# A change to a kernel

A Trainium2 kernel in raw Bass. Each change is traced through the code before it is run; then its result is given, and at the end why.

## The inputs

From the reference program:

~~~python
D_MODEL = 1024
BATCH = 1
SEQ = 512
DEPTH = 2
DEC_BATCH = 8
DEC_SEQ = 16
PAST_LEN = 1024
CHUNK = 64
N_EVEN = (DEPTH + 1) // 2
N_ODD = DEPTH // 2
H_A = 4
DK_A = 64
DV_A = 128
R_A = 16
GATE_NORM_A = 16.0
A_QK = H_A * DK_A
A_V = H_A * DV_A
H_B = 8
D_B = 64
B_W = H_B * D_B
BAND_CHUNKS = 8
WIN_B = BAND_CHUNKS * CHUNK
MAX_REL = 128
H_C = 16
D_C = 64
C_W = H_C * D_C
Q_BLOCK = 128
FOX_BIAS_INIT = 2.0
D_FF = 2816
EPS = 1e-6
E_IN = 2 * A_QK + 2 * A_V + R_A + 3 * B_W
O_IN = 3 * C_W + H_C
kernel_name = "hybrid_streaming_gla_band_fox_macaron"
_drawn_inputs = setup_inputs
def setup_inputs(seed: int = 0) -> dict:
    key = jax.random.key(seed)
    ks = iter(jax.random.split(key, 32))
    def nrm(shape, scale):
        return jax.random.normal(next(ks), shape, jnp.float32) * scale
    lb = min(WIN_B, PAST_LEN)
    return {
        "x_prompt": nrm((BATCH, SEQ, D_MODEL), 1.0),
        "x_sample": nrm((DEC_BATCH, DEC_SEQ, D_MODEL), 1.0),
        "state_gla": nrm((N_EVEN, DEC_BATCH, H_A, DK_A, DV_A), 0.5),
        "cache_band_k": nrm((N_EVEN, DEC_BATCH, lb, H_B, D_B), 1.0),
        "cache_band_v": nrm((N_EVEN, DEC_BATCH, lb, H_B, D_B), 1.0),
        "cache_fox_k": nrm((N_ODD, DEC_BATCH, PAST_LEN, H_C, D_C), 1.0),
        "cache_fox_v": nrm((N_ODD, DEC_BATCH, PAST_LEN, H_C, D_C), 1.0),
        "cache_fox_logf": jax.nn.log_sigmoid(FOX_BIAS_INIT + nrm((N_ODD, DEC_BATCH, PAST_LEN, H_C), 1.0)),
        "norm_g": 1.0 + nrm((DEPTH, 3, D_MODEL), 0.05),
        "ffn_w_gu": nrm((DEPTH, 2, D_MODEL, 2 * D_FF), D_MODEL ** -0.5),
        "ffn_w_down": nrm((DEPTH, 2, D_FF, D_MODEL), D_FF ** -0.5),
        "even_w_in": nrm((N_EVEN, D_MODEL, E_IN), D_MODEL ** -0.5),
        "gla_w_alpha_up": nrm((N_EVEN, R_A, A_QK), R_A ** -0.5),
        "gla_b_alpha": nrm((N_EVEN, A_QK), 0.1),
        "gla_norm_g": 1.0 + nrm((N_EVEN, DV_A), 0.05),
        "band_rel_bias": nrm((N_EVEN, H_B, 2 * MAX_REL + 1), 0.5),
        "even_w_out": nrm((N_EVEN, A_V + B_W, D_MODEL), (A_V + B_W) ** -0.5),
        "odd_w_in": nrm((N_ODD, D_MODEL, O_IN), D_MODEL ** -0.5),
        "fox_b_f": FOX_BIAS_INIT + nrm((N_ODD, H_C), 0.1),
        "odd_w_out": nrm((N_ODD, C_W, D_MODEL), C_W ** -0.5),
        "final_norm_g": 1.0 + nrm((D_MODEL,), 0.05),
    }
def setup_inputs(seed=0):
    import zlib
    import numpy as np
    out = dict(_drawn_inputs(seed))
    spreads = {}
    factors = {}
    for name, (base, spread) in spreads.items():
        noise = np.random.default_rng([zlib.crc32(name.encode()), seed]).standard_normal(out[name].shape)
        drawn = base * np.exp(spread * noise) if base else spread * noise
        out[name] = __import__('jax').numpy.asarray(drawn.astype(out[name].dtype))
    for name, factor in factors.items():
        out[name] = (out[name] * factor).astype(out[name].dtype)
    return out
~~~

## The kernel

This version passes the check below. Parts that the changes do not touch are left out, as marked.

~~~python
import numpy as np
import concourse.bass as bass
from concourse import mybir
from contextlib import ExitStack
F32 = mybir.dt.float32
F32R = mybir.dt.float32r
BF16 = mybir.dt.bfloat16
I32 = mybir.dt.int32
ALU = mybir.AluOpType
ACT = mybir.ActivationFunctionType
P = 128
D_MODEL, SEQ, DEC_BATCH, DEC_SEQ, PAST = 1024, 512, 8, 16, 1024
T = SEQ + DEC_BATCH * DEC_SEQ
TT = T // P
# ... lines 15 to 17 left out
FF_A = 12
FF_B = D_FF // P - FF_A
CHUNK, WIN = 64, 512
H_A, DK, DV = 4, 64, 128
# ... lines 22 to 49 left out
def trunk_program(nc, ins, outs):
# ... lines 51 to 62 left out
    def place(name, shape, dt, at):
        return nc.alloc_sbuf_tensor_at(name, shape, dt, offset=at)
# ... lines 65 to 84 left out
    ident = const("ident", [P, P])
    ones = const("ones", [P, P])
    mean_model = const("mean_model", [P, 1])
    mean_head = const("mean_head", [P, 1])
    gains = const("gains", [P, (NORMS + 1) * KT])
    keep16 = const("keep16", [P, P])
# ... lines 91 to 96 left out
    rs = [const(f"rs{i}", [P, 20]) for i in range(4)]
# ... lines 98 to 108 left out
    keep64 = const("keep64", [P, P])
    own_rows = const("own_rows", [P, DEC_BATCH])
    w_alpha = const("w_alpha", [R_A + 1, H_A * DK])
    head_gain = const("head_gain", [P, 1])
    chunk_last = const("chunk_last", [P, 2, 16])
    at_e = (c_at[0] + 63) // 64 * 64
    end = nc.sbuf_usable_end
    tile_b = T * 4
    inv_rms = place("inv_rms", [P, T], F32, at_e + 7 * tile_b)
    qa = place("qa", [P, 2, T], F32, at_h)
    ka = place("ka", [P, 2, T], F32, at_h + 2 * tile_b)
    ag = place("ag", [P, 4, T], F32, at_h + 4 * tile_b)
    va = place("va", [P, TT, 512], F32, at_h + 8 * tile_b)
    qb = place("qb", [P, 4, T], F32, at_h + 12 * tile_b)
    kb = place("kb", [P, 4, T], F32, at_h + 16 * tile_b)
    vb = place("vb", [P, TT, 512], F32, at_h + 20 * tile_b)
    ls_tmp = place("ls_tmp", [P, TT * 256], F32, at_g)
    decay = place("decay", [P, 2, T], F32, at_g)
    o_head = place("o_head", [P, H_A, T], F32, at_g)
# ... lines 128 to 137 stand in the diff
    att = place("att", [P, TT, 512], F32, at_xn)
    k_own = place("k_own", [P, DEC_BATCH, 256], F32, at_xn + 10240)
    s_hist = place("s_hist", [P, 9, 2, P], F32, at_xn + 18432)
    k_tok = place("k_tok", [P, TT, 256], F32, at_g + 2 * tile_b)
    s_dec = place("s_dec", [P, DEC_BATCH, 2, P], F32, at_xn + 32768)
    RING = 5
    kv_ring = [place(f"kv_ring{r}", [P, 4, 512], F32, at_w + r * SLAB * 4) for r in range(RING)]
    p_s = place("p_s", [P, 2, 2, SEQ], F32, at_w + RING * SLAB * 4)
    def attention_tiles(tag, at_prompt, at_sample, cols):
        t = {}
        t["p_bias"] = place(tag + "_p_bias", [P, 2, 2, SEQ], F32, at_prompt)
        t["p_pt"] = place(tag + "_p_pt", [P, 2, 2, SEQ], F32, at_prompt + 8192)
        t["s_pt"] = place(tag + "_s_pt", [P, cols], F32, at_prompt + 16384)
        assert at_prompt + 16384 + cols * 4 <= end
        t["s_s"] = [place(f"{tag}_s_s{u}", [P, cols], F32, at_sample + u * cols * 4) for u in range(2)]
# ... lines 153 to 156 left out
    band_tiles = attention_tiles("band", at_e, at_g, WIN + P)
    fox_tiles = attention_tiles("fox", at_dead, at_g, PAST + P)
    qc = place("qc", [P, KT, T], F32, at_hid[1])
    kc = place("kc", [P, KT, T], F32, at_hid[1] + KT * tile_b)
    vc = place("vc", [P, TT, D_MODEL], F32, at_hid[1] + 2 * KT * tile_b)
    clf = place("clf", [P, 8, P], F32, at_e)
    after_w = place("after_w", [P, 1024], F32, at_e + 4096)
    c_after = place("c_after", [P, 1024], F32, at_e + 8192)
    upto_w = place("upto_w", [P, SEQ], F32, at_e + 12288)
    lf_tok = place("lf_tok", [P, TT, H_C], F32, at_e + 14336)
    logit = place("logit", [H_C, T], F32, at_g)
    lf = place("lf", [H_C, T], F32, at_g + tile_b)
    lf_tmp = place("lf_tmp", [H_C, T], F32, at_g + 2 * tile_b)
    neg_f = place("neg_f", [H_C, T], F32, at_g + 3 * tile_b)
    ps = ctx.enter_context(nc.psum_tensor("ps", [P, 8, 512], F32))
    def unit_ap(u):
        return ps[:, 2 * u:2 * u + 2, 0:HALF]
    def flat(bank, n, cols):
        return ps[:, bank:bank + n, :].rearrange("p b c -> p (b c)")[:, 0:cols]
# ... lines 176 to 198 left out
    rs_step, diag_done = sem("rs_step"), sem("diag_done")
# ... lines 200 to 208 left out
    def load_slabs(sp, ph, kind, first, count, n0, fresh=0, given=0):
# ... lines 210 to 213 left out
        for s in range(given, fresh):
            src, width = slab_src(ph, kind, first + s)
            sp.dma_start(w_raw[:, (n0 + s) % 2, 0:width], src).then_inc(raw_loaded[(n0 + s) % 2], 16)
        with sp.Fori(fresh // 2, count // 2) as i:
            for u in range(2):
                one(first + 2 * i + u, n0 + 2 * i + u, (n0 + u) % 2)
# ... lines 220 to 224 left out
    def hi_next(i, step, u, n0, units_before, cols=SLAB):
# ... lines 226 to 229 left out
        nc.scalar.activation(w_hi[:, slot, 0:cols], w_raw[:, slot, 0:cols], ACT.Copy).then_inc(hi_done, 1)
    def lo_next(pool, n, slot, cols=SLAB):
        pool.wait_ge(hi_done, n + 1)
        nc.gpsimd.tensor_tensor(out=w_lo[:, slot, 0:cols], in0=w_raw[:, slot, 0:cols],
                                in1=w_hi[:, slot, 0:cols].bitcast(F32),
                                op=ALU.subtract).then_inc(lo_done, 1)
    def mm_tile(unit, slot, tile0, kts, a_hi, a_lo, before_k=None):
        last = None
        for k in range(kts):
# ... lines 239 to 242 left out
            for t, (w_part, a_part) in enumerate(terms):
                for half in range(2):
                    last = nc.tensor.matmul(ps[:, 2 * unit + half, 0:HALF], w_part[:, slot, w:w + P],
# ... lines 246 to 250 left out
    RS_OPS = 2 + 3 * 3
    def rs_chain(dve, src, c0, cols, done0):
        ms, y, a, b = (t[:, c0:c0 + cols] for t in rs)
        nc.vector.tensor_scalar(out=ms, in0=src, scalar1=EPS, scalar2=None, op0=ALU.add).then_inc(rs_step, 1)
        dve.wait_ge(rs_step, done0 + 1)
        nc.vector.tensor_scalar(out=y.bitcast(I32), in0=ms.bitcast(I32), scalar1=-0.5, scalar2=RSQRT_SEED,
                                op0=ALU.mult, op1=ALU.add).then_inc(rs_step, 1)
        n = done0 + 2
        for _ in range(3):
            dve.wait_ge(rs_step, n)
            nc.vector.tensor_tensor(out=a, in0=y, in1=y, op=ALU.mult).then_inc(rs_step, 1)
            dve.wait_ge(rs_step, n + 1)
            nc.vector.scalar_tensor_tensor(out=b, in0=a, scalar=-0.5, in1=ms, op0=ALU.mult,
                                           op1=ALU.mult).then_inc(rs_step, 1)
            dve.wait_ge(rs_step, n + 2)
            nc.vector.scalar_tensor_tensor(out=y, in0=b, scalar=1.5, in1=y, op0=ALU.add,
                                           op1=ALU.mult).then_inc(rs_step, 1)
            n += 3
    RS_NORM0 = {}
    at = 0
    for r in range(NORMS + 1):
        RS_NORM0[r] = at
# ... lines 273 to 279 stand in the diff
        DIAG0[r] = at
        at += TT
        if r < len(PLAN) and PLAN[r]["kind"] == "even":
            DIAG0["gla"] = at
            at += TT * H_A
    def norm_stats(pe, r, q0):
# ... lines 286 to 290 left out
        bank = 2 * ((q0 + 1) % 4)
        for tt in range(TT):
            last = nc.tensor.matmul(ps[:, bank, tt:tt + 1], sq_sum[:, tt * P:(tt + 1) * P], mean_model[:, :],
                                    start=True, stop=True)
        last.then_inc(stats_ready, 1)
    def norm_spread(pe, r, q0):
        pe.wait_ge(diag_done, DIAG0[r] + TT)
        bank = 2 * ((q0 + 1) % 4)
        for tt in range(TT):
            last = nc.tensor.matmul(flat(bank, 2, T)[:, tt * P:(tt + 1) * P], ones[:, :],
                                    gate[:, 0, tt * P:(tt + 1) * P], start=True, stop=True)
        last.then_inc(unit_ready, 1)
    def norm_dve(dve, r, q0):
        bank = 2 * ((q0 + 1) % 4)
        dve.wait_ge(stats_ready, r + 1)
        rs_chain(dve, ps[:, bank, 0:TT], 0, TT, RS_NORM0[r])
        dve.wait_ge(rs_step, RS_NORM0[r] + RS_OPS)
        for tt in range(TT):
            nc.vector.tensor_scalar(out=gate[:, 0, tt * P:(tt + 1) * P], in0=ident[:, :],
                                    scalar1=rs[1][:, tt:tt + 1], scalar2=None,
                                    op0=ALU.mult).then_inc(diag_done, 1)
# ... lines 312 to 314 left out
        nc.vector.tensor_copy(inv_rms[:, :], flat(bank, 2, T)).then_inc(unit_free, 1)
        dve.wait_ge(unit_free, q0 + 1)
    def final_norm(dve, q0):
        norm_dve(dve, NORMS, q0)
        dve.wait_ge(unit_ready, q0 + 1)
        for k in range(KT):
            nc.vector.scalar_tensor_tensor(out=y_out[:, k, :], in0=x_res[:, k, :],
                                           scalar=gains[:, NORMS * KT + k:NORMS * KT + k + 1],
                                           in1=flat(2 * ((q0 + 1) % 4), 2, T), op0=ALU.mult,
                                           op1=ALU.mult).then_inc(y_done, 1)
    def split_dve(dve, r, m, k0, side):
        hi, lo = xn[side]
        g_col = gains[:, r * KT + m:r * KT + m + 1] if isinstance(m, int) else gains[:, bass.ds(m + r * KT, 1)]
        nc.vector.tensor_scalar(out=row_of(hi, m), in0=row_of(x_res, m), scalar1=g_col, scalar2=None,
                                op0=ALU.mult).then_inc(xn_hi_done, 1)
        dve.wait_ge(xn_hi_done, m + (k0 + 1))
        nc.vector.scalar_tensor_tensor(out=row_of(lo, m), in0=row_of(x_res, m), scalar=g_col,
                                       in1=row_of(hi, m).bitcast(F32), op0=ALU.mult,
                                       op1=ALU.subtract).then_inc(xn_lo_done, 1)
    def add_dve(dve, m, q, u, coef):
        dve.wait_ge(unit_ready, q + 1)
        nc.vector.scalar_tensor_tensor(out=tile_of(x_res, m), in0=unit_ap(u), scalar=coef, in1=tile_of(x_res, m),
                                       op0=ALU.mult, op1=ALU.add).then_inc(unit_free, 1)
    def acc_dve(dve, m, u, sq_base):
# ... lines 339 to 341 left out
        nc.vector.tensor_tensor(out=sq_sum[:, :], in0=sq_sum[:, :], in1=gate[:, u % 2, :],
                                op=ALU.add).then_inc(acc_done, 1)
    def sq_act(act, m, u, sq_base):
# ... lines 345 to 350 left out
        nc.scalar.activation(gate[:, u % 2, :], row_of(x_res, m), ACT.Square).then_inc(sq_done, 1)
# ... lines 352 to 407 left out
    def ffn_act(act, ph):
# ... lines 409 to 412 left out
        for kind, count, per, n0, q0 in ffn_segments(ph):
            if kind.startswith("up"):
                hb = h0 + (0 if kind == "up_a" else FF_A)
                def body(i, u, before):
# ... lines 417 to 421 left out
                    nc.scalar.activation(row_of(h_hi, s), prod[:, u, :], ACT.Copy).then_inc(h_hi_done, 1)
# ... lines 423 to 469 left out
    def ffn_dve(dve, ph):
# ... lines 471 to 473 left out
        for kind, count, per, n0, q0 in ffn_segments(ph):
            if kind.startswith("up"):
                hb = h0 + (0 if kind == "up_a" else FF_A)
                def body(s, u, g_unit, u_unit):
# ... lines 478 to 480 left out
                    nc.vector.tensor_tensor(out=halves(gate[:, u, :]), in0=unit_ap(g_unit % 4),
                                            in1=halves(inv_rms[:, :]), op=ALU.mult).then_inc(unit_free, 1)
                    dve.wait_ge(unit_ready, s * 2 + (q0 + 2))
                    nc.vector.tensor_tensor(out=halves(prod[:, u, :]), in0=unit_ap(u_unit % 4),
                                            in1=halves(inv_rms[:, :]), op=ALU.mult).then_inc(unit_free, 1)
                    dve.wait_ge(silu_done, s + (hb + 1))
                    dve.wait_ge(unit_free, s * 2 + (q0 + 2))
                    nc.vector.tensor_tensor(out=prod[:, u, :], in0=prod[:, u, :], in1=gate[:, u, :],
                                            op=ALU.mult).then_inc(prod_done, 1)
# ... lines 490 to 620 left out
    def proj_dve(dve, ph, small, fm_tiles, tok_dst, own):
# ... lines 622 to 634 left out
        for s in range(TOK_SLABS):
            dst = tok_dst(s)
            for tt in range(TT):
                dve.wait_ge(unit_ready, q0 + 4 * s + (1, 2, 4)[tt // 2])
                ins_ = nc.vector.tensor_scalar(out=dst[:, tt, :], in0=ps[:, (2 * q0 + tt) % 8, 0:256],
                                               scalar1=rs[1][:, tt:tt + 1], scalar2=None, op0=ALU.mult)
                if tt in (1, 3, 4):
                    ins_.then_inc(unit_free, 2 if tt == 4 else 1)
# ... lines 643 to 666 left out
    class Attention:
# ... lines 668 to 745 left out
        def load_sample_bias(self, sp, n):
            if n >= 2:
                sp.wait_ge(self.spt_ready, len(self.parts) * (n - 1))
            for cols, src in self.loads["sample_bias"](n):
                sp.dma_start(self.tiles["s_s"][n % 2][:, cols], src).then_inc(self.sbias_loaded[n % 2], 16)
# ... lines 751 to 769 left out
        def pe(self, pe):
# ... lines 771 to 773 left out
            def logits(i, it):
                g, n, cols = 8 * i + 2 * it, P * (it + 1), slice(it * P, (it + 1) * P)
                if g:
                    pe.wait_ge(self.max_step, g)
                for hh in range(2):
                    rows = slice(64 * hh, 64 * hh + 64)
# ... lines 780 to 796 left out
            def values(i, it):
# ... lines 798 to 800 left out
                for jt in range(it + 1):
                    for hh in range(2):
                        rows = slice(64 * hh, 64 * hh + 64)
# ... lines 804 to 853 left out
            def s_turn_out(n):
                pe.wait_ge(self.so_scaled, n + 1)
                nc.tensor.transpose(ps[:, 7, P:2 * P], s_o[:, :], ident[:, :]).then_inc(self.sot_ready, 1)
            self.run("pe", dict(S=logits, T=turn_probs, V=values, sS=s_logits, sT=s_turn_probs, sV=s_values,
                                sX=s_turn_out))
        def act(self, act, first_slab):
# ... lines 860 to 867 left out
            def copy_probs(i, l):
# ... lines 869 to 872 left out
                nc.scalar.activation(p_pt[:, hh, it % 2, 0:n], ps[:, 2, 0:n], ACT.Copy).then_inc(self.pt_copied, 1)
            def out_hi(i):
                act.wait_ge(self.o_ready, 4 * i + 4)
                nc.scalar.activation(self.o_hi[:, i + self.out0, 0:SEQ], ps[:, 3, 0:SEQ],
                                     ACT.Copy).then_inc(self.ot_hi, 1)
# ... lines 878 to 882 left out
            def s_copy_probs(n, part):
# ... lines 884 to 887 left out
                nc.scalar.activation(s_pt[:, t0 * P:(t0 + count) * P], ps[:, 4 + t0 // 4, 0:count * P],
                                     ACT.Copy).then_inc(self.spt_copied, 1)
            def s_out_hi(n):
                b, g = self.stream(n)
                act.wait_ge(self.sot_ready, n + 1)
                for hh in range(2):
                    nc.scalar.activation(self.out_ap(self.o_hi, b, g, hh), self.turned(hh),
                                         ACT.Copy).then_inc(self.sot_hi, 1)
            self.run("act", dict(E=exps, C=copy_probs, H=out_hi, sE=s_exps, sC=s_copy_probs, sH=s_out_hi,
                                 W=lambda i: first_slab()))
        def out_ap(self, t, b, g, hh):
            return t[64 * hh:64 * hh + 64, self.out0 + 4 * g:self.out0 + 4 * g + 4,
                     SEQ + b * DEC_SEQ:SEQ + (b + 1) * DEC_SEQ]
        def turned(self, hh):
            return ps[64 * hh:64 * hh + 64, 7, P:2 * P].rearrange("p (j h i) -> p j h i", j=4, h=2)[:, :, hh, :]
        def pool(self, pool):
            qz_s = self.tiles["qz_s"]
            pool.wait_ge(masks_cast, 5)
            def s_queries(n):
# ... lines 907 to 909 left out
                frames = self.q[:, 4 * g:4 * g + 4, SEQ + b * DEC_SEQ:SEQ + (b + 1) * DEC_SEQ]
                nc.gpsimd.tensor_tensor(out=qz_s[:, n % 2, :, :].rearrange("p j (h i) -> p j h i", h=2),
                                        in0=frames.unsqueeze(2).broadcast_to([P, 4, 2, DEC_SEQ]),
                                        in1=own_head[:, :].unsqueeze(1).unsqueeze(3).broadcast_to([P, 4, 2, DEC_SEQ]),
                                        op=ALU.mult).then_inc(self.sqz_done, 1)
            def scale_probs(i, l):
# ... lines 916 to 918 left out
                nc.gpsimd.tensor_scalar(out=tile, in0=tile, scalar1=row_inv[:, l:l + 1], scalar2=None,
                                        op0=ALU.mult).then_inc(self.scaled, 1)
            self.run("pool", dict(N=scale_probs, sQ=s_queries))
        def dve(self, dve):
            p_bias, s_s, s_o = (self.tiles[t] for t in ("p_bias", "s_s", "s_o"))
            def maxes(i, l):
# ... lines 925 to 932 left out
                nc.vector.tensor_tensor_reduce(out=p_s[:, hh, it % 2, 0:n], in0=p_bias[:, i % 2, hh, b0:b0 + n],
                                               in1=ps[:, hh, 0:n], scale=-1.0, scalar=-LOWEST, op0=ALU.add,
# ... lines 935 to 938 left out
            def out_lo(i):
                dve.wait_ge(self.ot_hi, i + 1)
                nc.vector.tensor_tensor(out=self.o_lo[:, i + self.out0, 0:SEQ], in0=ps[:, 3, 0:SEQ],
                                        in1=self.o_hi[:, i + self.out0, 0:SEQ].bitcast(F32),
                                        op=ALU.subtract).then_inc(self.ot_lo, 1)
            def s_maxes(n):
                cols, u = self.cached + P, n % 2
# ... lines 946 to 948 left out
                nc.vector.tensor_tensor_reduce(out=s_s[u][:, 0:cols], in0=s_s[u][:, 0:cols], in1=flat(4, 3, cols),
                                               scale=-1.0, scalar=-LOWEST, op0=ALU.add, op1=ALU.min,
                                               accum_out=s_neg_max[:, u:u + 1]).then_inc(self.smax_step, 1)
            def s_scale_out(n):
# ... lines 953 to 957 left out
                nc.vector.tensor_scalar(out=s_o[:, :], in0=ps[:, 7, 0:P], scalar1=s_row_inv[:, u:u + 1],
                                        scalar2=None, op0=ALU.mult).then_inc(self.so_scaled, 1)
# ... lines 960 to 971 left out
    p_bias_dram = nc.dram_tensor("p_bias_dram", (H_C, PB_COPIES, SEQ), F32, kind="Internal").ap()
    s_bias_dram = nc.dram_tensor("s_bias_dram", (P, DEC_SEQ, PAST + P), F32, kind="Internal").ap()
# ... lines 974 to 978 left out
    fox = Attention(
        "fox", H_C // 2, PAST, qc, kc, vc, 0, xn[1], True, FOX_ORDER, fox_tiles,
        dict(keys=lambda n, ch: ins["fox_kc"][n % 2, n // 2, :, 4 * ch:4 * ch + 4, :],
             values=lambda n, ch: ins["fox_vc"][n % 2, n // 2, :, 4 * ch:4 * ch + 4, :],
                 prompt_bias=lambda i, hh: p_bias_dram[2 * i + hh].unsqueeze(1).broadcast_to([PB_COPIES, P // PB_COPIES, SEQ]),
             bias_cols=lambda it: 0,
             sample_bias=lambda n: [(slice(0, PAST + P),
                                     s_bias_dram[8 * n:8 * n + 8].rearrange("h i c -> (h i) c"))]))
    g = lambda name: sem("gla_" + name)
    g_ls, g_loga, g_exp, g_last, g_dec = (g(n) for n in ("ls", "loga", "exp", "last", "dec"))
    g_qk, g_kown, g_att, g_attm = (g(n) for n in ("qk", "kown", "att", "attm"))
    g_kv, g_s, g_sd, g_o, g_oc, g_sq, g_stat = (g(n) for n in ("kv", "s", "sd", "o", "oc", "sq", "stat"))
# ... lines 991 to 997 stand in the diff
        unit = lambda n: flat(2 * ((q + n) % 4), 2, 1024)
        if s == 2:
            for tt in range(TT):
                if tt in (0, 4):
                    pe.wait_ge(unit_free, q - 3 + tt // 4)
                last = nc.tensor.matmul(unit(tt // 4)[:, tt % 4 * 256:(tt % 4 + 1) * 256], ar[:, tt * P:(tt + 1) * P],
# ... lines 1004 to 1006 left out
        elif s == 4:
            pe.wait_ge(g_loga, 1)
            for ft in range(2):
                pe.wait_ge(unit_free, q - 3 + ft)
                for tt in range(TT):
                    last = nc.tensor.matmul(unit(ft)[:, tt * P:(tt + 1) * P],
                                            log_a[:, tt * 256 + ft * P:tt * 256 + (ft + 1) * P],
# ... lines 1014 to 1020 stand in the diff
                for ft in range(2):
                    c0 = tt % 4 * 256 + ft * P
                    last = nc.tensor.transpose(unit(tt // 4)[:, c0:c0 + P], ka[:, ft, tt * P:(tt + 1) * P],
# ... lines 1024 to 1107 stand in the diff
            nc.scalar.activation(ls_tmp[:, :], log_a[:, :], ACT.Abs).then_inc(g_ls, 1)
            act.wait_ge(g_ls, 1)
            nc.scalar.activation(ls_tmp[:, :], ls_tmp[:, :], ACT.Exp, scale=-1.0).then_inc(g_ls, 1)
            act.wait_ge(g_ls, 2)
            nc.scalar.activation(ls_tmp[:, :], ls_tmp[:, :], ACT.Ln, bias=1.0).then_inc(g_ls, 1)
        elif s == 4:
            act.wait_ge(unit_free, fm_unit(ph, 4) + 8)
            nc.scalar.activation(e_cum[:, :, :], decay[:, :, :], ACT.Exp).then_inc(g_exp, 1)
            nc.scalar.activation(k_in[:, :, :], decay[:, :, :], ACT.Exp, scale=-1.0).then_inc(g_exp, 1)
        elif s == 5:
            act.wait_ge(g_dec, 4)
            nc.scalar.activation(decay[:, :, :], decay[:, :, :], ACT.Exp, scale=-1.0).then_inc(g_exp, 1)
# ... lines 1120 to 1135 stand in the diff
    def gla_among_dve(dve, ph, j):
        def take_units(s, copies):
            q = fm_unit(ph, s) + 2 * s - 2
            for n, (dst, cols) in enumerate(copies):
                dve.wait_ge(unit_ready, q + n + 1)
                nc.vector.tensor_copy(dst, flat(2 * ((q + n) % 4), 2, cols)).then_inc(unit_free, 1)
        spans = ((0, SEQ, CHUNK, 0), (SEQ, T, DEC_SEQ, 8))
        if j == 4:
            take_units(2, ((log_a[:, 0:1024], 1024), (log_a[:, 1024:1280], 256)))
        elif j == 6:
# ... lines 1146 to 1148 left out
        elif j == 8:
# ... lines 1150 to 1156 left out
        elif j == 9:
            dve.wait_ge(g_last, 4)
            dve.wait_ge(g_exp, 2)
            for ft in range(2):
                for lo, hi, n, at_ in spans:
                    nc.vector.tensor_tensor(
                        out=decay[:, ft, lo:hi].rearrange("p (c i) -> p c i", i=n),
                        in0=decay[:, ft, lo:hi].rearrange("p (c i) -> p c i", i=n),
# ... lines 1165 to 1184 stand in the diff
            turned = k_tok[:, :, :].rearrange("p t c -> p (t c)")
# ... lines 1186 to 1226 stand in the diff
                dve.wait_ge(g_on, 2 * h)
# ... lines 1228 to 1258 stand in the diff
        pool.wait_ge(p_state_stored, 16)
        for h in range(H_A):
            pool.wait_ge(g_ohi, h + 1)
            nc.gpsimd.tensor_tensor(out=xn[0][1][:, h, :], in0=o_head[:, h, :], in1=xn[0][0][:, h, :].bitcast(F32),
                                    op=ALU.subtract).then_inc(g_olo, 1)
    f_ls, f_lf, f_loaded, f_scratch = (sem("fgate_" + n) for n in ("ls", "lf", "loaded", "scratch"))
    def fgate_pe(pe, ph, s):
        n = OWN_UNITS["odd"].get(s, 0)
        q = fm_unit(ph, s) + 2 * s - n
        bank = lambda k: 2 * ((q + k) % 4)
        if s == 4:
            pe.wait_ge(unit_free, q - 3)
            pe.wait_ge(f_lf, 1)
            for tt in range(TT):
                last = nc.tensor.transpose(ps[:, bank(0), tt * H_C:(tt + 1) * H_C], lf[:, tt * P:(tt + 1) * P],
                                           ident[0:H_C, 0:H_C])
            last.then_inc(unit_ready, 1)
        elif s == 6:
# ... lines 1277 to 1279 left out
            for tt in range(TT - 1):
                nc.tensor.matmul(ps[0:H_C, b, tt * P:SEQ], lf_tok[:, tt, :], upto_w[:, 0:SEQ - tt * P],
                                 start=tt == 0, stop=tt == TT - 2)
            nc.tensor.matmul(ps[0:H_C, b + 1, 0:P], lf_tok[:, TT - 1, :], keep16[:, :], start=True,
# ... lines 1284 to 1286 left out
            for t in range(7, -1, -1):
                for half in ((0, 1) if t >= 4 else (0,)):
                    j0 = 512 * half
                    n_keys = min(512, P * (t + 1) - j0)
                    c0 = 896 - P * t + j0
                    last = nc.tensor.matmul(ps[:, b + half, 0:n_keys], clf[:, t, :], after_w[:, c0:c0 + n_keys],
# ... lines 1293 to 1302 left out
    def fgate_dve(dve, ph, j):
# ... lines 1304 to 1307 left out
        elif j == 8:
            q = fm_unit(ph, 4) + 8 - 1
            dve.wait_ge(unit_ready, q + 1)
            nc.vector.tensor_copy(lf_tok[:, :, :].rearrange("p t h -> p (t h)"),
                                  ps[:, 2 * (q % 4), 0:TT * H_C]).then_inc(unit_free, 1)
        elif j == 12:
            q = fm_unit(ph, 6) + 12 - 2
            dve.wait_ge(unit_ready, q + 1)
            nc.vector.tensor_scalar(out=neg_f[:, :], in0=flat(2 * (q % 4), 2, T)[0:H_C], scalar1=-1.0, scalar2=None,
                                    op0=ALU.mult).then_inc(unit_free, 1)
            dve.wait_ge(unit_ready, q + 2)
            nc.vector.tensor_copy(c_after[:, :], flat(2 * ((q + 1) % 4), 2, PAST)).then_inc(unit_free, 1)
    EVEN = next(ph for ph in PLAN if ph["kind"] == "even")
    ODD = next(ph for ph in PLAN if ph["kind"] == "odd")
    consts = [(ident, "ident"), (ones, "ones"), (mean_model, "mean_model"), (mean_head, "mean_head"),
              (cum64, "cum64"), (cum16, "cum16"), (keep64, "keep64"), (keep16, "keep16"),
# ... lines 1324 to 1327 left out
    def _(sp):
# ... lines 1329 to 1337 left out
        for ph in PLAN:
            if ph["kind"] == "ffn":
                for kind, count, per, n0, q0 in ffn_segments(ph):
                    first = FF_A if kind == "up_b" else 0
                    load_slabs(sp, ph, kind, first, count, n0, fresh=2 if n0 == 0 else 0, given=1 if n0 == 0 else 0)
# ... lines 1343 to 1346 left out
            if ph["kind"] == "odd":
# ... lines 1348 to 1353 left out
                sp.dma_start(p_bias_dram, neg_f[:, 0:SEQ].unsqueeze(1).broadcast_to([H_C, PB_COPIES, SEQ])
                             ).then_inc(f_scratch, 16)
                for b in range(DEC_BATCH):
                    sp.dma_start(s_bias_dram[b * H_C:(b + 1) * H_C, :, PAST:],
                                 neg_f[:, SEQ:].unsqueeze(1).broadcast_to([H_C, DEC_SEQ, P])).then_inc(f_scratch, 16)
                half = DEC_SEQ // 2
                repeated = c_after[:, :].unsqueeze(1).broadcast_to([P, half, PAST])
# ... lines 1361 to 1366 left out
                sp.wait_ge(f_scratch, 16 * (3 + DEC_BATCH))
# ... lines 1368 to 1374 left out
            if ph["kind"] == "even":
                sp.wait_ge(unit_free, m["out"][1])
                sp.dma_start(s_dec[:, :, :, :], ins["state"]).then_inc(s_dec_loaded, 16)
                for n in (0, 1):
                    band.load_keys(sp, n)
                band.load_values(sp, 0, 0)
                band.load_keys(sp, 2)
# ... lines 1382 to 1390 stand in the diff
                band.first_slabs_space(sp)
            else:
                sp.wait_ge(unit_free, m["out"][1])
                fox.load_keys(sp, 0)
                sp.dma_start(outs["fox_v"][:, :, early:], vc[:, :, early:]).then_inc(kv_odd_stored, 16)
                fox.load_keys(sp, 1)
# ... lines 1397 to 1409 left out
    def _(pool):
# ... lines 1411 to 1418 left out
        for ph in PLAN:
            if ph["kind"] == "ffn":
                ffn_pool(pool, ph)
            else:
                proj_pool(pool, ph)
                if ph["kind"] == "even":
                    gla_pool(pool, ph)
                    pool.wait_ge(g_olo, H_A)
                    pool.wait_ge(s_state_stored, 16)
                    band.pool(pool)
                else:
                    pool.wait_ge(unit_free, mix_at(ph)["out"][1])
                    pool.wait_ge(f_scratch, 16 * (3 + DEC_BATCH))
# ... lines 1432 to 1435 left out
    def _(act):
        act.wait_ge(half_loaded, 16)
        nc.scalar.activation(w_hi[:, 0, 0:SLAB // 2], w_raw[:, 0, 0:SLAB // 2], ACT.Copy).then_inc(half_hi, 1)
        act.wait_ge(raw_loaded[0], 16)
        nc.scalar.activation(w_hi[:, 0, SLAB // 2:], w_raw[:, 0, SLAB // 2:], ACT.Copy).then_inc(hi_done, 1)
        for k in range(KT):
            act.wait_ge(x_loaded[k // 2], 16)
            nc.scalar.activation(first_squares[:, k, :], x_res[:, k, :], ACT.Square).then_inc(sq_done, 1)
        for ph in PLAN:
            if ph["kind"] == "ffn":
                ffn_act(act, ph)
            elif ph["kind"] == "even":
# ... lines 1448 to 1452 left out
            else:
                proj_act(act, ph, lambda s: fgate_act(act, ph, s))
                act.wait_ge(unit_free, mix_at(ph)["out"][1])
                act.wait_ge(f_scratch, 16 * (3 + DEC_BATCH))
# ... lines 1457 to 1461 left out
    def _(dve):
# ... lines 1463 to 1467 left out
        for k in range(KT):
            dve.wait_ge(sq_done, k + 1)
            dve.wait_ge(acc_done, k + 1)
            nc.vector.tensor_tensor(out=sq_sum[:, :], in0=sq_sum[:, :], in1=first_squares[:, k, :],
                                    op=ALU.add).then_inc(acc_done, 1)
        dve.wait_ge(consts_loaded, 16 * len(consts))
        nc.vector.tensor_copy(ident_b[:, :], ident[:, :]).then_inc(masks_cast, 1)
# ... lines 1475 to 1480 left out
        for ph in PLAN:
            if ph["kind"] == "ffn":
                ffn_dve(dve, ph)
            elif ph["kind"] == "even":
                nc.vector.memset(ar[:, :], 1.0).then_inc(g_ar, 1)
                def take_ar(unit):
                    dve.wait_ge(g_ar, 1)
                    nc.vector.tensor_tensor(out=halves(ar[0:R_A, :]), in0=unit_ap(unit)[0:R_A],
                                            in1=halves(inv_rms[0:R_A, :]), op=ALU.mult).then_inc(unit_free, 1)
                proj_dve(dve, ph, take_ar,
                         [(qa, 0, SCALE), (qa, 1, SCALE), (ka, 0, 1.0), (ka, 1, 1.0)]
# ... lines 1492 to 1496 left out
                dve.wait_ge(g_olo, H_A)
# ... lines 1498 to 1501 left out
            else:
                def take_logits(unit):
                    nc.vector.tensor_tensor(out=halves(logit[:, :]), in0=unit_ap(unit)[0:H_C],
                                            in1=halves(inv_rms[0:H_C, :]), op=ALU.mult).then_inc(unit_free, 1)
                    dve.wait_ge(unit_free, ph["unit"] + 2)
                    nc.vector.tensor_scalar(out=logit[:, :], in0=logit[:, :], scalar1=bias_f[:, 0:1], scalar2=None,
                                            op0=ALU.add).then_inc(logit_done, 1)
# ... lines 1509 to 1511 left out
                dve.wait_ge(f_scratch, 16 * (3 + DEC_BATCH))
# ... lines 1513 to 1518 left out
    def _(pe):
        for ph in PLAN:
            if ph["kind"] == "ffn":
                ffn_pe(pe, ph)
            elif ph["kind"] == "even":
# ... lines 1524 to 1526 left out
                pe.wait_ge(g_olo, H_A)
# ... lines 1528 to 1634 left out
~~~

## The check

Each version is built for the chip and then run in the instruction-level simulator with its race detector on. The run must end, and the outputs must be finite and agree with the reference within bounds. A version can fail by a data race, a semaphore race, a deadlock, NaN or inf, wrong values, a read of memory that it has not written, or a refusal by the build. The simulator fills memory that was never written with NaN and refuses most reads of bytes that still belong to an earlier tile.

## Change 1, to the kernel above

~~~diff
--- before.py
+++ after.py
@@ -128,10 +128,9 @@
     ar = place("ar", [R_A + 1, T], F32, at_e)
     log_a = place("log_a", [P, TT * 256], F32, at_e + tile_b)
     e_cum = place("e_cum", [P, 2, T], F32, at_e + 3 * tile_b)
-    qa1 = place("qa1", [P, 2, T], F32, at_e + tile_b)
     k_in = place("k_in", [P, 2, T], F32, at_e + 5 * tile_b)
     assert at_e + 7 * tile_b <= end
-    sq_head = place("sq_head", [P, T], F32, at_e)
+    sq_head = [place(f"sq_head{u}", [P, T], F32, at_e + u * tile_b) for u in range(2)]
     diag_a = place("diag_a", [P, 2, TT, P], F32, at_e + 5 * tile_b)
     o_tmp = place("o_tmp", [P, T], F32, at_e + 7 * tile_b)
     assert at_e + 8 * tile_b <= end
@@ -273,7 +272,7 @@
         at += RS_OPS
         if r < len(PLAN) and PLAN[r]["kind"] == "even":
             RS_NORM0["gla"] = at
-            at += RS_OPS * H_A
+            at += RS_OPS * 2
     DIAG0 = {}
     at = 0
     for r in range(NORMS + 1):
@@ -991,7 +990,6 @@
     g_r, g_on, g_sg, g_ohi, g_olo, g_ar = (g(n) for n in ("r", "on", "sg", "ohi", "olo", "ar"))
     s_dec_loaded, p_state_stored, s_state_stored = sem("s_dec_loaded"), sem("p_state_stored"), sem("s_state_stored")
     kv_even_stored, kv_odd_stored, logf_stored = sem("kv_even_stored"), sem("kv_odd_stored"), sem("logf_stored")
-    q_head = (qa, qa1)
     head_rows = [slice(64 * (h % 2), 64 * (h % 2) + 64) for h in range(H_A)]
     def gla_among_pe(pe, ph, s):
         q = fm_unit(ph, s) + 2 * s - 2
@@ -1014,7 +1012,7 @@
                                             (cum16 if tt == TT - 1 else cum64)[:, :], start=True, stop=True)
                 last.then_inc(unit_ready, 1)
         elif s == IN_SLABS:
-            pe.wait_ge(g_qk, 6)
+            pe.wait_ge(g_qk, 3)
             for tt in range(TT):
                 if tt in (0, 4):
                     pe.wait_ge(unit_free, q - 3 + tt // 4)
@@ -1024,84 +1022,94 @@
                                                ident[:, :])
                 if tt in (3, 4):
                     last.then_inc(unit_ready, 1)
+    def head_psum(h):
+        return flat((2, 4, 0, 6)[h], 2, T)
+    def pair_stats(pair):
+        return ps[:, (5, 7)[pair], 256:256 + 2 * TT]
+    def chunk_kv(c):
+        c0 = c // 2 % 2 * 256
+        return ps[:, c % 2, c0:c0 + 256].rearrange("p (a v) -> p a v", a=2)
+    def pair_att(tt):
+        c0 = tt % 2 * 256
+        return ps[:, 2:8, c0:c0 + 256].rearrange("p (b r) (a c) -> p b r a c", r=2, a=2)[:, tt // 2, :, :, :]
+    def stream_kv(b):
+        return ps[:, 2 + b // 2, b % 2 * 256:b % 2 * 256 + 256].rearrange("p (a v) -> p a v", a=2)
     def gla_pe(pe, ph):
         m = mix_at(ph)
         pe.wait_ge(unit_free, m["out"][1])
         for tt in range(TT):
             for h in range(H_A):
                 cols = slice(tt * P, (tt + 1) * P)
-                last = nc.tensor.matmul(ps[:, 3 + tt, h * P:(h + 1) * P], k_in[:, h // 2, cols],
-                                        q_head[h % 2][:, h // 2, cols], start=True, stop=True)
+                last = nc.tensor.matmul(pair_att(tt)[:, h % 2, h // 2, :], k_in[head_rows[h], h // 2, cols],
+                                        qa[head_rows[h], h // 2, cols], start=True, stop=True)
             last.then_inc(g_att, 1)
         for c in range(SEQ // CHUNK):
             rows = slice(64 * (c % 2), 64 * (c % 2) + 64)
-            if c >= 2:
-                pe.wait_ge(g_s, 4 * (c - 1))
-            for pair in range(2):
-                last = nc.tensor.matmul(ps[:, c % 2, pair * 256:(pair + 1) * 256],
-                                        k_tok[rows, c // 2, pair * P:(pair + 1) * P],
-                                        va[rows, c // 2, pair * 256:(pair + 1) * 256], start=True, stop=True)
+            if c >= 4:
+                pe.wait_ge(g_s, 2 * (c - 3))
+            for h in range(H_A):
+                last = nc.tensor.matmul(chunk_kv(c)[head_rows[h], h // 2, :],
+                                        k_tok[rows, c // 2, h * DK:(h + 1) * DK],
+                                        va[rows, c // 2, h * P:(h + 1) * P], start=True, stop=True)
             last.then_inc(g_kv, 1)
         pe.wait_ge(g_attm, TT)
-        pe.wait_ge(g_s, 4 * (SEQ // CHUNK))
+        pe.wait_ge(g_s, 2 * (SEQ // CHUNK))
         pe.wait_ge(s_dec_loaded, 16)
-        def head_out(h):
-            q, pair = q_head[h % 2], h // 2
-            o = flat(2 + 2 * (h % 2), 2, T)
-            if h >= 2:
-                pe.wait_ge(g_oc, h - 1)
+        def pair_out(pair):
+            heads = (2 * pair, 2 * pair + 1)
             for tt in range(TT):
-                nc.tensor.matmul(o[:, tt * P:(tt + 1) * P], va[:, tt, h * P:(h + 1) * P],
-                                 att[:, tt, h * P:(h + 1) * P], start=True, stop=False)
+                for h in heads:
+                    nc.tensor.matmul(head_psum(h)[:, tt * P:(tt + 1) * P], va[:, tt, h * P:(h + 1) * P],
+                                     att[:, tt, h * P:(h + 1) * P], start=True, stop=False)
                 if tt < TT - 1:
                     for c in (2 * tt, 2 * tt + 1):
                         if c:
                             cols = slice(c * CHUNK, (c + 1) * CHUNK)
-                            last = nc.tensor.matmul(o[:, cols], s_hist[:, c, pair, :], q[:, pair, cols],
-                                                    start=False, stop=c % 2 == 1)
+                            for h in heads:
+                                nc.tensor.matmul(head_psum(h)[:, cols], s_hist[head_rows[h], c, pair, :],
+                                                 qa[head_rows[h], pair, cols], start=False, stop=c % 2 == 1)
                 else:
                     for b in range(DEC_BATCH):
                         cols = slice(SEQ + b * DEC_SEQ, SEQ + (b + 1) * DEC_SEQ)
-                        last = nc.tensor.matmul(o[:, cols], s_dec[:, b, pair, :], q[:, pair, cols],
-                                                start=False, stop=b == DEC_BATCH - 1)
+                        for h in heads:
+                            last = nc.tensor.matmul(head_psum(h)[:, cols], s_dec[head_rows[h], b, pair, :],
+                                                    qa[head_rows[h], pair, cols], start=False,
+                                                    stop=b == DEC_BATCH - 1)
             last.then_inc(g_o, 1)
-        def head_stat(h):
-            pe.wait_ge(g_sq, h + 1)
-            for tt in range(TT):
-                last = nc.tensor.matmul(ps[:, 6, h * TT + tt:h * TT + tt + 1], sq_head[:, tt * P:(tt + 1) * P],
-                                        mean_head[:, :], start=True, stop=True)
-            last.then_inc(g_stat, 1)
+        def pair_stat(pair):
+            pe.wait_ge(g_oc, 2 * pair + 2)
+            for h in (2 * pair, 2 * pair + 1):
+                pe.wait_ge(g_sq, h + 1)
+                for tt in range(TT):
+                    last = nc.tensor.matmul(pair_stats(pair)[:, h % 2 * TT + tt:h % 2 * TT + tt + 1],
+                                            sq_head[h % 2][:, tt * P:(tt + 1) * P], mean_head[:, :], start=True,
+                                            stop=True)
+                last.then_inc(g_stat, 1)
         def head_spread(h):
             pe.wait_ge(diag_done, DIAG0["gla"] + TT * (h + 1))
-            if h:
-                pe.wait_ge(g_on, 2 * h - 1)
             for tt in range(TT):
-                last = nc.tensor.matmul(flat(0, 2, T)[:, tt * P:(tt + 1) * P], ones[:, :], diag_a[:, h % 2, tt, :],
+                last = nc.tensor.matmul(head_psum(h)[:, tt * P:(tt + 1) * P], ones[:, :], diag_a[:, h % 2, tt, :],
                                         start=True, stop=True)
             last.then_inc(g_r, 1)
-        head_out(0)
-        head_out(1)
-        head_stat(0)
-        head_out(2)
+        def streams_kv(first):
+            pe.wait_ge(g_kown, 1)
+            for b in range(first, first + 4):
+                for h in range(H_A):
+                    last = nc.tensor.matmul(stream_kv(b)[head_rows[h], h // 2, :], k_own[:, b, h * DK:(h + 1) * DK],
+                                            va[:, TT - 1, h * P:(h + 1) * P], start=True, stop=True)
+                last.then_inc(g_kv, 1)
+        pair_out(0)
+        pair_out(1)
+        pair_stat(0)
         head_spread(0)
-        head_stat(1)
-        head_out(3)
         head_spread(1)
-        head_stat(2)
-        pe.wait_ge(g_kown, 1)
-        pe.wait_ge(g_oc, 3)
-        for b in range(DEC_BATCH):
-            if b >= 2:
-                pe.wait_ge(g_sd, 4 * (b - 1))
-            for pair in range(2):
-                last = nc.tensor.matmul(ps[:, 2 + b % 2, pair * 256:(pair + 1) * 256],
-                                        k_own[:, b, pair * P:(pair + 1) * P],
-                                        va[:, TT - 1, pair * 256:(pair + 1) * 256], start=True, stop=True)
-            last.then_inc(g_kv, 1)
-            if b == 3:
-                head_stat(3)
-                head_spread(2)
+        pair_stat(1)
+        pe.wait_ge(g_on, 2)
+        streams_kv(0)
+        head_spread(2)
         head_spread(3)
+        pe.wait_ge(g_on, 4)
+        streams_kv(4)
     def gla_among_act(act, ph, s):
         if s == 2:
             act.wait_ge(unit_free, fm_unit(ph, 2) + 4)
@@ -1120,16 +1128,18 @@
         elif s == 6:
             nc.scalar.activation(ag[:, :, :], ag[:, :, :], ACT.Silu).then_inc(g_sg, 1)
     def gla_act(act, ph):
-        for h in range(H_A):
-            act.wait_ge(g_o, h + 1)
-            if h == 2:
+        for pair in range(2):
+            heads = (2 * pair, 2 * pair + 1)
+            act.wait_ge(g_o, pair + 1)
+            if pair:
                 act.wait_ge(g_kown, 1)
-            nc.scalar.activation(o_head[:, h, :], flat(2 + 2 * (h % 2), 2, T), ACT.Copy).then_inc(g_oc, 1)
-            act.wait_ge(g_oc, h + 1)
-            if h:
-                act.wait_ge(g_stat, h)
-            nc.scalar.activation(sq_head[:, :], o_head[:, h, :], ACT.Square).then_inc(g_sq, 1)
-        act.wait_ge(g_o, H_A)
+            for h in heads:
+                nc.scalar.activation(o_head[:, h, :], head_psum(h), ACT.Copy).then_inc(g_oc, 1)
+            for h in heads:
+                act.wait_ge(g_oc, h + 1)
+                if pair:
+                    act.wait_ge(g_stat, h - 1)
+                nc.scalar.activation(sq_head[h % 2][:, :], o_head[:, h, :], ACT.Square).then_inc(g_sq, 1)
         for h in range(H_A):
             act.wait_ge(g_on, 2 * h + 2)
             nc.scalar.activation(xn[0][0][:, h, :], o_head[:, h, :], ACT.Copy).then_inc(g_ohi, 1)
@@ -1165,20 +1175,14 @@
                         in1=chunk_last[:, ft, at_:at_ + 8].unsqueeze(2).broadcast_to([P, 8, n]),
                         op=ALU.subtract).then_inc(g_dec, 1)
         elif j == 10:
-            nc.vector.tensor_tensor(out=qa1[64:P, :, :], in0=qa[64:P, :, :], in1=e_cum[64:P, :, :],
+            nc.vector.tensor_tensor(out=qa[:, :, :], in0=qa[:, :, :], in1=e_cum[:, :, :],
                                     op=ALU.mult).then_inc(g_qk, 1)
-            nc.vector.tensor_tensor(out=qa[0:64, :, :], in0=qa[0:64, :, :], in1=e_cum[0:64, :, :],
-                                    op=ALU.mult).then_inc(g_qk, 1)
-        elif j == 11:
-            nc.vector.memset(qa1[0:64, :, :], 0.0).then_inc(g_qk, 1)
-            dve.wait_ge(g_qk, 1)
-            nc.vector.memset(qa[64:P, :, :], 0.0).then_inc(g_qk, 1)
         elif j == 12:
             nc.vector.tensor_tensor(out=k_in[:, :, :], in0=k_in[:, :, :], in1=ka[:, :, :],
                                     op=ALU.mult).then_inc(g_qk, 1)
         elif j == 13:
             dve.wait_ge(g_exp, 3)
-            dve.wait_ge(g_qk, 5)
+            dve.wait_ge(g_qk, 2)
             nc.vector.tensor_tensor(out=ka[:, :, :], in0=ka[:, :, :], in1=decay[:, :, :],
                                     op=ALU.mult).then_inc(g_qk, 1)
         elif j == 2 * IN_SLABS:
@@ -1186,41 +1190,39 @@
             take_units(IN_SLABS, ((turned[:, 0:1024], 1024), (turned[:, 1024:1280], 256)))
     def gla_dve(dve, ph):
         for tt in range(TT):
-            dve.wait_ge(g_att, tt + 1)
-            keep = (keep16 if tt == TT - 1 else keep64)[:, :].unsqueeze(1).broadcast_to([P, H_A, P])
-            nc.vector.tensor_tensor(out=att[:, tt, :].rearrange("p (h c) -> p h c", h=H_A),
-                                    in0=ps[:, 3 + tt, :].rearrange("p (h c) -> p h c", h=H_A), in1=keep,
-                                    op=ALU.mult).then_inc(g_attm, 1)
+            dve.wait_ge(g_att, min(tt // 2 * 2 + 2, TT))
+            keep = (keep16 if tt == TT - 1 else keep64)[:, :].unsqueeze(1).unsqueeze(1).broadcast_to([P, 2, 2, P])
+            nc.vector.tensor_tensor(out=att[:, tt, :].rearrange("p (a r c) -> p r a c", a=2, r=2), in0=pair_att(tt),
+                                    in1=keep, op=ALU.mult).then_inc(g_attm, 1)
         for c in range(SEQ // CHUNK):
             dve.wait_ge(g_kv, c + 1)
             if c:
-                dve.wait_ge(g_s, 4 * c)
-            for h in range(H_A):
-                rows, pair = head_rows[h], h // 2
-                kv = ps[rows, c % 2, pair * 256 + (h % 2) * P:pair * 256 + (h % 2 + 1) * P]
+                dve.wait_ge(g_s, 2 * c)
+            for pair in range(2):
+                kv = chunk_kv(c)[:, pair, :]
                 if c == 0:
-                    ins_ = nc.vector.tensor_copy(s_hist[rows, 1, pair, :], kv)
+                    ins_ = nc.vector.tensor_copy(s_hist[:, 1, pair, :], kv)
                 else:
                     col = (c + 1) * CHUNK - 1
-                    ins_ = nc.vector.scalar_tensor_tensor(out=s_hist[rows, c + 1, pair, :],
-                                                          in0=s_hist[rows, c, pair, :],
-                                                          scalar=e_cum[rows, pair, col:col + 1], in1=kv,
+                    ins_ = nc.vector.scalar_tensor_tensor(out=s_hist[:, c + 1, pair, :], in0=s_hist[:, c, pair, :],
+                                                          scalar=e_cum[:, pair, col:col + 1], in1=kv,
                                                           op0=ALU.mult, op1=ALU.add)
                 ins_.then_inc(g_s, 1)
         dve.wait_ge(unit_free, mix_at(ph)["out"][1])
         nc.vector.tensor_tensor(out=k_own[:, :, :], in0=k_tok[:, TT - 1, :].unsqueeze(1).broadcast_to([P, DEC_BATCH, 256]),
                                 in1=own_rows[:, :].unsqueeze(2).broadcast_to([P, DEC_BATCH, 256]),
                                 op=ALU.mult).then_inc(g_kown, 1)
-        def head_norm(h):
-            dve.wait_ge(g_stat, h + 1)
-            rs_chain(dve, ps[:, 6, h * TT:(h + 1) * TT], h * TT, TT, RS_NORM0["gla"] + h * RS_OPS)
-            dve.wait_ge(rs_step, RS_NORM0["gla"] + (h + 1) * RS_OPS)
-            if h >= 2:
-                dve.wait_ge(g_r, h - 1)
-            for tt in range(TT):
-                nc.vector.tensor_scalar(out=diag_a[:, h % 2, tt, :], in0=ident[:, :],
-                                        scalar1=rs[1][:, h * TT + tt:h * TT + tt + 1], scalar2=None,
-                                        op0=ALU.mult).then_inc(diag_done, 1)
+        def pair_norm(pair):
+            dve.wait_ge(g_stat, 2 * pair + 2)
+            rs_chain(dve, pair_stats(pair), pair * 2 * TT, 2 * TT, RS_NORM0["gla"] + pair * RS_OPS)
+            dve.wait_ge(rs_step, RS_NORM0["gla"] + (pair + 1) * RS_OPS)
+            if pair:
+                dve.wait_ge(g_r, 2)
+            for h in (2 * pair, 2 * pair + 1):
+                for tt in range(TT):
+                    nc.vector.tensor_scalar(out=diag_a[:, h % 2, tt, :], in0=ident[:, :],
+                                            scalar1=rs[1][:, h * TT + tt:h * TT + tt + 1], scalar2=None,
+                                            op0=ALU.mult).then_inc(diag_done, 1)
         def head_gated(h):
             dve.wait_ge(g_r, h + 1)
             if h:
@@ -1228,31 +1230,25 @@
             else:
                 dve.wait_ge(g_sg, 1)
             nc.vector.scalar_tensor_tensor(out=o_tmp[:, :], in0=o_head[:, h, :], scalar=head_gain[:, 0:1],
-                                           in1=flat(0, 2, T), op0=ALU.mult, op1=ALU.mult).then_inc(g_on, 1)
+                                           in1=head_psum(h), op0=ALU.mult, op1=ALU.mult).then_inc(g_on, 1)
             dve.wait_ge(g_on, 2 * h + 1)
             nc.vector.tensor_tensor(out=o_head[:, h, :], in0=o_tmp[:, :], in1=ag[:, h, :],
                                     op=ALU.mult).then_inc(g_on, 1)
         def stream_states(b):
             dve.wait_ge(g_kv, SEQ // CHUNK + b + 1)
-            for h in range(H_A):
-                rows, pair = head_rows[h], h // 2
-                col = SEQ + (b + 1) * DEC_SEQ - 1
+            col = SEQ + (b + 1) * DEC_SEQ - 1
+            for pair in range(2):
                 nc.vector.scalar_tensor_tensor(
-                    out=s_dec[rows, b, pair, :], in0=s_dec[rows, b, pair, :], scalar=e_cum[rows, pair, col:col + 1],
-                    in1=ps[rows, 2 + b % 2, pair * 256 + (h % 2) * P:pair * 256 + (h % 2 + 1) * P],
-                    op0=ALU.mult, op1=ALU.add).then_inc(g_sd, 1)
-        head_norm(0)
-        head_norm(1)
+                    out=s_dec[:, b, pair, :], in0=s_dec[:, b, pair, :], scalar=e_cum[:, pair, col:col + 1],
+                    in1=stream_kv(b)[:, pair, :], op0=ALU.mult, op1=ALU.add).then_inc(g_sd, 1)
+        pair_norm(0)
         head_gated(0)
-        head_norm(2)
         head_gated(1)
-        for b in range(3):
+        pair_norm(1)
+        for b in range(4):
             stream_states(b)
         head_gated(2)
-        for b in range(3, 6):
-            stream_states(b)
-        head_norm(3)
-        for b in range(6, DEC_BATCH):
+        for b in range(4, DEC_BATCH):
             stream_states(b)
         head_gated(3)
     def gla_pool(pool, ph):
@@ -1382,9 +1378,9 @@
                 band.load_values(sp, 1, 0)
                 sp.dma_start(outs["band_k"], kb[:, :, :]).then_inc(kv_even_stored, 16)
                 sp.dma_start(outs["band_v"], vb[:, :, :]).then_inc(kv_even_stored, 16)
-                sp.wait_ge(g_s, 4 * (SEQ // CHUNK))
+                sp.wait_ge(g_s, 2 * (SEQ // CHUNK))
                 sp.dma_start(outs["p_state"], s_hist[:, SEQ // CHUNK, :, :]).then_inc(p_state_stored, 16)
-                sp.wait_ge(g_sd, 4 * DEC_BATCH)
+                sp.wait_ge(g_sd, 2 * DEC_BATCH)
                 sp.dma_start(outs["s_state"], s_dec[:, :, :, :]).then_inc(s_state_stored, 16)
                 sp.wait_ge(g_olo, H_A)
                 band.sp(sp, keys_given=3, values_given=2)
~~~

### Trace

1. Hunks in order.
- `qa1` goes; `sq_head` becomes two [128, 640] tiles at `at_e` and `at_e + tile_b` (`tile_b` = 2560).
- `rs_step` budget for "gla": `RS_OPS * 2` = 22.
- `q_head` goes; the `ka` transposes wait `g_qk` 3.
- New PSUM views: `head_psum` (banks 2-3, 4-5, 0-1, 6-7), `pair_stats` (banks 5, 7, columns 256:266), `chunk_kv` (banks 0, 1), `pair_att` (banks 2-7), `stream_kv` (banks 2-5).
- `gla_pe`: 64-row operands through `head_rows`, work in pairs, new order; the `g_oc` wait in `head_out`, the `g_on` wait in `head_spread` and the `g_sd` wait go.
- `gla_act`: copies and squares per pair; `g_o` now reaches 2.
- `gla_among_dve`: one multiply of `qa`, memsets gone, `g_qk` wait 2.
- `gla_dve`: two ops per chunk and stream, `pair_norm`, new order.
- SP waits: `g_s` 16, `g_sd` 16.

2. Counts. `g_qk`: j=10, 12, 13 give 1, 2, 3; waits 2 and 3 fit. `g_s`: 8 × 2 = 16. `g_sd`: 8 × 2 = 16. `rs_step`: two chains of 11 = 22. `diag_done`: 4 × 5 = 20 = `TT * H_A`. `g_kv`: 8 + 8. All waits can be met by count.

3. Attention scores. `pair_att(tt)[:, h % 2, h // 2, :]` is bank 2 + 2·(tt//2) + h%2, column (tt%2)·256 + (h//2)·128. tt=0: banks 2, 3; tt=3: banks 4, 5 at 256; tt=4: banks 6, 7. Row tiles 0 and 64 write different banks, as the Trainium skill, PSUM — Partial Sum Buffer, requires. Can DVE read a bank PE still writes? `dve.wait_ge(g_att, min(tt // 2 * 2 + 2, TT))` gives 2, 2, 4, 4, 5, so both tiles of a bank pair are complete. Column a·256 + r·128 of `att` is head 2a + r, matching `h * P`.

4. Chunk states. `chunk_kv(c)`: bank c%2, columns 0, 0, 256, 256, 0, 0, 256, 256. Reuse of the same bytes: c=4 overwrites c=0's and waits `g_s` 2, which is DVE's two reads of c=0; c=7 waits 8, covering c=3. Same bank, other columns: c=2 writes bank 0 at 256:512 with no wait, while DVE, released by `g_kv` 1, may read bank 0 at 0:256 on all 128 partitions. The old `pe.wait_ge(g_s, 4 * (c - 1))` closed this. DVE must first finish five `att` multiplies, so the overlap is possible, not certain. At c=4, `g_s` 2 does not cover DVE's read of c=2 in bank 0, which becomes ready at that same count. That page states that different addresses in one bank and quadrant still collide. The pair is unordered by the printed lines.

5. `pair_out(0)` and (1). Waits `g_attm` 5 and `g_s` 16 clear all banks. Heads 2, 3 use banks 0-1 and 6-7, untouched by ACT's copies of heads 0, 1, so the lost `g_oc` wait is harmless. In one bank, `start=True` for tile tt+1 is issued after tile tt's group has ended, and matmuls complete in program order. The 128-row matmul and the 64-row ones share a bank in sequence; the Trainium skill does not say whether that mix collides.

6. `sq_head[1]` lies on the old `log_a` bytes, last read by PE at s=4, before `pair_out` raises `g_o`; ACT writes it after `g_o` and before PE's `g_sq` wait. `e_cum` at 7680 is clear of 5120. Rewrite for h=2 waits `g_stat` 1, h=3 waits 2: each is the reader of that tile.

7. `pair_stats`. `flat(4, 2, 640)` uses bank 5 columns 0:128, so 256:266 is separate data. `pair_stat(0)` waits `g_oc` 2, after ACT's read of bank 5. `head_spread(1)` writes bank 5 after `diag_done` 10, which follows `rs_chain(0)`'s read. `pair_stat(1)` waits `g_oc` 4; `head_spread(3)` follows `pair_norm(1)` likewise. `head_spread(2)` follows `g_oc` 4 in PE order. `diag_a` reuse waits `g_r` 2.

8. Streams. `stream_kv(b)`: b=0,1 bank 2; b=2,3 bank 3; b=4,5 bank 4; b=6,7 bank 5; even b at 0:256, odd b at 256:512. `pe.wait_ge(g_on, 2)` covers `head_gated(0)`'s read of banks 2-3, and `g_on` 4 covers banks 4-5. Against `stream_states`: PE writes b=1 right after raising `g_kv` 9, with no wait, and `dve.wait_ge(g_kv, SEQ // CHUNK + b + 1)` lets DVE read b=0 in bank 2 at 9. For b=0..3 DVE first runs `head_gated(1)` and `pair_norm(1)`, and nothing there follows `streams_kv(0)`: `g_stat` 4 is raised before it. The accesses are unordered, though the 16 matmuls probably end first in time. For b=4..7 the timing is tighter. PE runs `head_spread(2)`, `head_spread(3)`, then `streams_kv(4)`; DVE runs eight small state ops, `head_gated(2)`, then `stream_states(4)`. Two 640-column DVE ops plus eight others likely outlast PE's 26 matmuls, so overlap in time is again doubtful; ordering is still absent for b=4 against 5 and b=6 against 7.

9. Deadlock? `pair_stat(1)` needs `g_sq` 4, which needs `g_stat` 2 and `g_kown` 1, both earlier. `g_on` 2 comes from `head_gated(0)` after `g_r` 1. `head_spread(2)` needs `pair_norm(1)`, which needs `g_stat` 4 and `g_r` 2, both raised before. `stream_states(0..3)` needs `streams_kv(0)`, issued ahead of the spreads. No cycle forms.

10. Removed `act.wait_ge(g_o, H_A)`: ACT already waits `g_o` 2 at pair 1, so PE's reads of `att` and `s_hist` precede the `xn` writes. `s_dec` updates follow `g_kv`, raised after `pair_out(1)`. Do the `xn[0][0]` writes meet `k_own`? ACT writes h=0 at `g_on` 2 and h=2 at `g_on` 6; `k_own` sits at `at_xn + 10240`, exactly 4 × 2560 above `at_xn`. The placement of `xn` is left out, so this stays undecided. Pool's writes wait `p_state_stored` 16 and `g_ohi`; h=0 may run before `streams_kv(4)` reads `k_own`, as it could before late streams in the old order; the deciding offsets are not printed.

11. Legality. Operands start at partition 0 or 64 on both sides, outputs of 64 partitions start at 0 or 64, each DVE op has one PSUM input, `pair_att` has three free dims. `qa` at j=10 reads `e_cum` as the removed ops did; the preceding `g_exp` 2 wait at j=9 stands.

12. Weighing. Counts, values and same-byte reuse close. What stays open is the same-bank, different-column pairing of PE writes with DVE reads: `chunk_kv` c against c−2, met first, at c=2 and most likely in time at c=4 to 7, where PE is released by the very `g_s` count that starts DVE on the same bank; then the stream pairs. No printed wait orders them. The forecast is a PSUM bank conflict reported as a data race; a pass needs a detector that tracks bytes only.

Verdict before the run: it fails with a data race (chance of passing: 30 in 100).

### Result

The version failed with a data race.

~~~text
PsumBankConflict: PSUM bank conflict (core 0): DVE READ(ps) and the earlier PE WRITE(ps) both use PSUM bank 0, partitions 0-31, and nothing orders them: the earlier instruction is PE instruction #4540 and engine DVE is only synchronized with PE instructions through #4533.
Prior Instruction I-9341 :  PE Matmult out=[dt.float32@ps_set+384:[[4096, 64], [1, 128]]] in=[dt.float32@va_102_set+768:[[2560, 64], [1, 128]], dt.float32@k_tok_120_set+384:[[1280, 64], [1, 64]]] start_tensor_calc=True stop_tensor_calc=True tile_size=(64, 64) tile_position=(0, 0) 
Current Instruction I-4527 : DVE TensorCopy wait:S[gla_kv]>=1 out=[dt.float32@s_hist_119_set+256:[[2304, 128], [1, 128]]] in=[dt.float32@ps_set:[[4096, 128], [1, 128]]]  update:S[gla_s]++1
~~~

## Trying a fix

Step 4 found this fault: PE #4540 writes chunk 2 at `ps_set+384`, while I-4527 reads chunk 0 in bank 0, synchronized only through PE #4533. PE must wait for reads of c-2; DVE's stream reads, named in step 8, must wait for both streams of their bank.

~~~diff
--- before.py
+++ after.py
@@ -1046,6 +1046,6 @@
         for c in range(SEQ // CHUNK):
             rows = slice(64 * (c % 2), 64 * (c % 2) + 64)
-            if c >= 4:
-                pe.wait_ge(g_s, 2 * (c - 3))
+            if c >= 2:
+                pe.wait_ge(g_s, 2 * (c - 1))
             for h in range(H_A):
                 last = nc.tensor.matmul(chunk_kv(c)[head_rows[h], h // 2, :],
@@ -1236,5 +1236,5 @@
                                     op=ALU.mult).then_inc(g_on, 1)
         def stream_states(b):
-            dve.wait_ge(g_kv, SEQ // CHUNK + b + 1)
+            dve.wait_ge(g_kv, SEQ // CHUNK + b // 2 * 2 + 2)
             col = SEQ + (b + 1) * DEC_SEQ - 1
             for pair in range(2):
~~~

Chunk c now waits for `g_s` 2(c-1), so both reads of chunk c-2 precede its bank's next write. Stream reads wait for 10, 10, 12, 12, 14, 14, 16, 16, all reached by `g_kv`; PE needs no stream read before raising them, so no cycle forms. Copies, statistics and spreads already have bank waits. The main risk is a hidden fault in the mix of 128-row and 64-row matmuls in `pair_out`, or in left-out lines. A pass is more likely than not. Chance of passing: 80 in 100.

The patched version passed the check.

The run confirms that the two added orders satisfy the check, in the simulator and not on a chip; no run tests the stream wait alone. The patch cures both bank pairs. It gives up the four-slot lead of `chunk_kv`: PE is now at most two chunks ahead. "PE must wait" is too strong: DVE could instead wait `g_kv` c + 3 for c=0..5, with the change's own PE waits kept; each read of c would then follow the write of c + 2.

## Why change 1 failed

PSUM is guarded by bank and quadrant, so disjoint columns give no protection. The Trainium skill, PSUM — Partial Sum Buffer, states that a chip raises `PSUM_COLLISION` and can return wrong data if such accesses overlap in time.

Before the change, `pe.wait_ge(g_s, 4 * (c - 1))` held c until all four reads of c-2 ended. For streams, alternating banks and `pe.wait_ge(g_sd, 4 * (b - 1))` did the same for b-2.

The trace in hindsight. Steps 4 and 8 were the deciding ones; the run stopped at step 4's pair, so it did not test step 8's. Step 4's clause that c=2's read "becomes ready at that same count" is false: that read waits `g_s` 4, not 2. Step 12's "the very `g_s` count that starts DVE on the same bank" is false likewise: 2·(c − 3) starts DVE on chunk c − 3, in the other bank. The result settles step 12's doubt: the detector checks PSUM by bank, not by bytes alone. Step 10 rests on the left-out `xn` placement. The simulator accepted step 5's mixed row sizes in the patched version; that settles nothing for the chip.

To carry over. When a change packs two PSUM results into different columns of one bank and loosens or removes the reuse wait, list for each matmul the other engines' reads and writes of that bank and quadrant, not just of those bytes, and find the wait that orders each pair.
